# A change to a kernel

A Trainium2 kernel in raw Bass. Each change is traced through the code before it is run; then its result is given, and at the end why.

## The inputs

From the reference program:

~~~python
D_MODEL = 1024
BATCH = 1
SEQ = 2048
DEPTH = 1
CHUNK = 64
HEAD_DIM = 64
A_HEADS = 8
A_WIDTH = A_HEADS * HEAD_DIM
LEFT_CHUNKS = 8
BAND = (LEFT_CHUNKS + 1) * CHUNK
MAX_REL = 128
B_HEADS = 4
B_QK_DIM = HEAD_DIM
B_V_DIM = 2 * HEAD_DIM
B_WIDTH = B_HEADS * B_V_DIM
MIX_WIDTH = A_WIDTH + B_WIDTH
IN_WIDTH = 3 * A_WIDTH + 2 * (B_HEADS * 2 * B_QK_DIM) + B_WIDTH
ROPE_THETA = 500000.0
ROPE_DIM = B_QK_DIM // 4
Q_BLOCK = 128
N_EXPERTS = 32
TOP_K = 4
D_EXPERT = D_MODEL
SWIGLU_LIMIT = 7.0
SWIGLU_ALPHA = 1.702
EPS = 1e-6
NEG_INF = -1e30
N_MOD = 6
kernel_name = "hybrid_chunked_diffattn_moe_block"
_drawn_inputs = setup_inputs
def setup_inputs(seed: int = 0) -> dict:
    key = jax.random.key(seed)
    ks = jax.random.split(key, 24)
    f32 = jnp.float32
    nrm = lambda k, shp, sc: jax.random.normal(k, shp, f32) * sc
    x = nrm(ks[0], (BATCH, SEQ, D_MODEL), 1.0)
    c = nrm(ks[1], (BATCH, D_MODEL), 1.0)
    offset = jax.random.randint(ks[2], (BATCH, 1), 0, SEQ, dtype=jnp.int32)
    positions = (jnp.arange(SEQ, dtype=jnp.int32)[None, :] + offset).astype(jnp.int32)
    return {
        "x": x,
        "c": c,
        "positions": positions,
        "w_ada": nrm(ks[3], (DEPTH, D_MODEL, N_MOD * D_MODEL), 0.5 * D_MODEL ** -0.5),
        "b_ada": nrm(ks[4], (DEPTH, N_MOD * D_MODEL), 0.02),
        "g_mix_norm": 1.0 + nrm(ks[5], (DEPTH, D_MODEL), 0.02),
        "w_in": nrm(ks[6], (DEPTH, D_MODEL, IN_WIDTH), D_MODEL ** -0.5),
        "rel_bias": nrm(ks[7], (DEPTH, A_HEADS, 2 * MAX_REL + 1), 0.5),
        "lambda_q1": nrm(ks[8], (DEPTH, B_QK_DIM), 0.1),
        "lambda_k1": nrm(ks[9], (DEPTH, B_QK_DIM), 0.1),
        "lambda_q2": nrm(ks[10], (DEPTH, B_QK_DIM), 0.1),
        "lambda_k2": nrm(ks[11], (DEPTH, B_QK_DIM), 0.1),
        "g_subln": 1.0 + nrm(ks[12], (DEPTH, B_V_DIM), 0.02),
        "w_out": nrm(ks[13], (DEPTH, MIX_WIDTH, D_MODEL), MIX_WIDTH ** -0.5),
        "g_ffn_norm": 1.0 + nrm(ks[14], (DEPTH, D_MODEL), 0.02),
        "w_router": nrm(ks[15], (DEPTH, D_MODEL, N_EXPERTS), D_MODEL ** -0.5),
        "b_router": nrm(ks[16], (DEPTH, N_EXPERTS), 0.01),
        "w_gate_up": nrm(ks[17], (DEPTH, N_EXPERTS, D_MODEL, 2 * D_EXPERT), D_MODEL ** -0.5),
        "b_gate_up": nrm(ks[18], (DEPTH, N_EXPERTS, 2 * D_EXPERT), 0.02),
        "w_down": nrm(ks[19], (DEPTH, N_EXPERTS, D_EXPERT, D_MODEL), D_EXPERT ** -0.5),
        "b_down": nrm(ks[20], (DEPTH, N_EXPERTS, D_MODEL), 0.02),
        "g_final": 1.0 + nrm(ks[21], (D_MODEL,), 0.02),
    }
def setup_inputs(seed=0):
    import zlib
    import numpy as np
    out = dict(_drawn_inputs(seed))
    spreads = {}
    factors = {'g_mix_norm': 8.0,
     'rel_bias': 3.832,
     'lambda_q1': 4.527,
     'lambda_k1': 8.0,
     'lambda_q2': 200.0,
     'g_subln': 21.577,
     'g_ffn_norm': 3.436,
     'b_router': 4.693,
     'b_gate_up': 8.0,
     'b_down': 39.611,
     'g_final': 20.142,
     'lambda_k2': 3.482}
    for name, (base, spread) in spreads.items():
        noise = np.random.default_rng([zlib.crc32(name.encode()), seed]).standard_normal(out[name].shape)
        drawn = base * np.exp(spread * noise) if base else spread * noise
        out[name] = __import__('jax').numpy.asarray(drawn.astype(out[name].dtype))
    for name, factor in factors.items():
        out[name] = (out[name] * factor).astype(out[name].dtype)
    return out
~~~

## The kernel

This version passes the check below. Parts that the changes do not touch are left out, as marked.

~~~python
from contextlib import ExitStack
import numpy as np
import concourse.bass as bass
from concourse import mybir
P = 128
D = 1024
KT = D // P
SEQ = 2048
NT = SEQ // P
NG4 = SEQ // 512
NMOD = 6
HD = 64
# ... lines 13 to 18 left out
BAND_T = 5
BAND = BAND_T * P
MAX_REL = 128
RELW = 2 * MAX_REL + 1
# ... lines 23 to 30 stand in the diff
NEG = -1e30
LAM0 = 0.8 - 0.6
ROPE_HALF = 8
SCALE = HD ** -0.5
F32 = mybir.dt.float32
F32R = mybir.dt.float32r
I32 = mybir.dt.int32
# ... lines 38 to 41 left out
class Chain:
    def __init__(self, eng, sem, base=0):
        self.eng, self.sem, self.base, self.n = eng, sem, base, 0
# ... lines 45 to 48 left out
    def link(self, ins):
        self.add(ins)
        self.eng.wait_ge(self.sem, self.base + self.n)
def hold(eng, started, *waits):
    values = [(s, v if isinstance(v, int) else eng.to_reg(v)) for s, v in waits]
    eng.wait_ge(started, 1)
    for s, v in values:
        eng.wait_ge(s, v)
def build_program(nc, io):
    with ExitStack() as top:
        persistent = top
        def sb(ctx, name, shape, dt=F32):
            return ctx.enter_context(nc.sbuf_tensor(name, shape, dt))
        taken = []
        def sem(name):
            taken.append(nc.alloc_semaphore(name=name))
            return taken[-1]
        bank = [top.enter_context(nc.psum_tensor(f"bank{i}", [P, 512], F32)) for i in range(8)]
        ident = sb(persistent, "ident", [P, P])
        loaded = sem("constants_loaded")
        mod_d, o_d, acc_d, h2_d, list_d, toe_d = (
# ... lines 70 to 74 left out
        table = sb(persistent, "tile_table", [1, 128], I32)
# ... lines 76 to 86 left out
def stage1(nc, io, sb, sem, bank, ident, loaded, mod_d, toe_d, hT, cosT, sinT, rot):
    NCH = NMOD * D // 512
    with ExitStack() as ctx:
# ... lines 90 to 108 left out
        kh = sb(ctx, "kh", [P, SEQ])
# ... lines 110 to 126 left out
        xt_mm = sem("x_transposed")
# ... lines 128 to 133 left out
        pch = sem("stage1_pool_chain")
        toe_out = sem("toeplitz_stored")
        bias_out = sem("bias_tiles_stored")
        with nc.Block() as block:
            @block.sync
            def _(sp):
# ... lines 140 to 159 left out
            def _(pe):
                pe.wait_ge(c_rdy, 1)
                for n in range(NCH):
# ... lines 163 to 165 left out
                    for k in range(KT):
                        mm = pe.matmul(bank[n % 2][0:1, :], cact[:, k:k + 1], wada[:, n % 2, k, :],
                                       start=(k == 0), stop=(k == KT - 1))
                    mm.then_inc(m_mm, 1)
                    if n < 4:
                        pe.wait_ge(m_add, n + 1)
                        for j in range(4):
                            mm = pe.matmul(bank[2][:, 4 * n + j:4 * n + j + 1],
# ... lines 174 to 298 left out
def stage2(nc, io, sb, sem, bank, ident, o_d, toe_d, hT, cosT, sinT, rot):
    with ExitStack() as ctx:
# ... lines 301 to 308 left out
        PT = sb(ctx, "PT", [P, 4, 512])
# ... lines 310 to 321 left out
        go = sem("stage2_go")
        sconst = sem("stage2_constants")
        lamch, lam_dots, lam_exp = sem("lambda_chain"), sem("lambda_dots"), sem("lambda_exponentials")
        for group in ("A", "B"):
# ... lines 326 to 427 left out
            with nc.Block() as block:
# ... lines 429 to 548 left out
                def _(pool):
# ... lines 550 to 560 left out
                def _(dve):
# ... lines 562 to 574 left out
                    with dve.Fori(0, UNITS) as u:
                        ch = Chain(dve, s["dch"], u * PER)
                        for n in range(8):
                            cols = slice(n % 4 * 512, (n % 4 + 1) * 512)
                            raw, tmp = PT[:, n % 2, :], PT[:, 2 + n % 2, :]
# ... lines 580 to 591 left out
                        for step in range(NT + 1):
                            if step < NT:
# ... lines 594 to 598 left out
                                for c in range(2):
                                    for j, (kt, n) in enumerate(pieces):
# ... lines 601 to 608 left out
                                        cs = (kt - k0) * P
# ... lines 610 to 645 left out
def half(t):
# ... lines 647 to 650 left out
def stage3(nc, io, sb, sem, bank, ident, mod_d, o_d, acc_d, h2_d, list_d, table):
    with ExitStack() as ctx:
# ... lines 653 to 664 left out
        sq = sb(ctx, "sq3", [P, D])
# ... lines 666 to 672 left out
        iota = sb(ctx, "iota_e", [P, NE])
# ... lines 674 to 680 left out
        ex = sb(ctx, "ex", [P, 2, TOPK])
        es = sb(ctx, "es", [P, 2])
        oh = sb(ctx, "oh", [P, 2, TOPK, NE])
        M = sb(ctx, "M", [P, 2, NE])
        macc = sb(ctx, "macc", [P, NE])
        base = sb(ctx, "base", [P, 2, NE])
        ohs = sb(ctx, "ohs", [P, TOPK, NE])
# ... lines 688 to 696 stand in the diff
            "go", "constants_in", "weights_in", "oT_product", "oT_copied", "mix_product",
            "x1_ready", "squares_summed", "h2_ready", "h2T_product", "h2T_copied", "logits_product",
            "logits_copied", "exponentials", "max_negated", "onehots_ready", "ranks_product", "counts_added",
            "slots_ready", "pads_ready", "pool_chain", "prefilled",
# ... lines 701 to 703 left out
        o_in, x_in, acc_out, h2_out, scat = (
            [sem(f"s3_{n}{i}") for i in range(2)] for n in ("o_in", "x_in", "acc_stored", "h2_stored", "scattered"))
        NEARLY, NF, NM, NB = 7, 4, 5, 6
        with nc.Block() as block:
            @block.sync
            def _(sp):
                sp.dma_start(wout[:, :, :], io["w_out"].rearrange("(k p) n -> p k n", p=P)).then_inc(win, 16)
                for dst, src in ((gtm, mod_d[:, 2 * D:3 * D]), (sh2, mod_d[:, 3 * D:4 * D]),
                                 (g2s, mod_d[:, 4 * D:5 * D]), (g2, io["g_ffn_norm"])):
                    sp.dma_start(dst[:, :], src.broadcast_to([P, D])).then_inc(cin, 16)
                sp.dma_start(gsub[:, :], io["g_subln"].broadcast_to([P, P])).then_inc(cin, 16)
                sp.dma_start(br[:, :], io["b_router"].broadcast_to([P, NE])).then_inc(cin, 16)
                sp.dma_start(iota[:, :], io["iota_e"].broadcast_to([P, NE])).then_inc(cin, 16)
                sp.dma_start(eoff[:, :], io["expert_offset"].broadcast_to([P, NE])).then_inc(cin, 16)
                sp.dma_start(tri[:, :], io["tri"]).then_inc(cin, 16)
# ... lines 719 to 729 left out
            def _(pe):
                pe.wait_ge(cin, 176)
                pe.wait_ge(ini, 3)
                def step(t, b, early, front, middle, back):
                    if front:
                        pe.wait_ge(o_in[b], 16 * half(t - b) + 16)
                        pe.wait_ge(on_ok, B_HEADS * (t + 1))
                        for h in range(2):
                            wait(pe, oT_ev, 2 * t - 1 + h)
                            for j in range(4):
                                k = 4 * h + j
                                mm = pe.transpose(bank[h][:, j * P:(j + 1) * P], ot[:, b, k * P:(k + 1) * P],
# ... lines 742 to 745 left out
                        for h in range(2):
                            wait(pe, x1_ok, 2 * t - 1 + h)
                            for k in range(KT):
                                mm = pe.matmul(bank[2 + h][:, :], oT[:, b, k, :], wout[:, k, h * 512:(h + 1) * 512],
                                               start=(k == 0), stop=(k == KT - 1))
                            mm.then_inc(mix_mm, 1)
                    if middle:
                        c, tm = 1 - b, t - 1
                        pe.wait_ge(h2_ok, tm + 1)
                        for h in range(2):
                            wait(pe, hT_ev, 2 * tm - 1 + h)
                            for j in range(4):
                                k = 4 * h + j
                                mm = pe.transpose(bank[4 + h][:, j * P:(j + 1) * P], h2[:, c, k * P:(k + 1) * P],
# ... lines 760 to 763 left out
                        for k in range(KT):
                            mm = pe.matmul(bank[6][:, 0:NE], h2T[:, c, k, :], wr[:, k, :],
# ... lines 766 to 778 left out
            def _(act):
                def step(t, b, early, front, middle, back):
# ... lines 781 to 789 left out
                    if front:
                        act.wait_ge(x1_ok, 2 * t + 2)
                        wait(act, h2_ok, t)
                        act.activation(sq[:, :], xt[:, b, :], ACT.Square, accum_out=st[:, 0:1]).then_inc(sq_ok, 1)
                        act.wait_ge(ms_ok, t + 1)
                        act.activation(st[:, 2:3], st[:, 1:2], ACT.Sqrt).then_inc(rt_ok, 1)
                    if middle:
                        c, tm = 1 - b, t - 1
                        for h in range(2):
                            act.wait_ge(hT_mm, 2 * tm + 1 + h)
                            wait(act, lg_mm, tm - 1)
                            act.activation(h2T[:, c, 4 * h:4 * h + 4, :].rearrange("p a b -> p (a b)"),
                                           bank[4 + h][:, :], ACT.Copy).then_inc(hT_ev, 1)
                        act.wait_ge(nv_ok, tm + 1)
                        act.activation(ex[:, c, :], v8[:, c, 0:TOPK], ACT.Exp, bias=nv[:, c:c + 1],
                                       accum_out=es[:, c:c + 1]).then_inc(ex_ok, 1)
                pipelined(act, step)
            @block.gpsimd
            def _(pool):
# ... lines 809 to 822 stand in the diff
                        hold(pool, go, (x1_ok, 2 * t + 2))
                        pool.dma_start(acc_d[bass.ds(t * P, P), :], xt[:, b, :]).then_inc(acc_out[b], 16)
                        hold(pool, go, (h2_ok, t + 1))
                        pool.dma_start(h2_d[bass.ds(t * P, P), :], h2[:, b, :]).then_inc(h2_out[b], 16)
                    if back:
                        tb = t - 2
                        hold(pool, go, (slot_ok, tb + 1))
                        for k in range(TOPK):
# ... lines 831 to 834 left out
                for b in range(2):
                    pool.wait_ge(acc_out[b], 8 * NT)
                    pool.wait_ge(h2_out[b], 8 * NT)
                    pool.wait_ge(scat[b], 8 * NT * TOPK)
            @block.vector
            def _(dve):
                dve.wait_ge(cin, 176)
                dve.memset(ones[:, :], 1.0).then_inc(ini, 1)
                dve.memset(macc[:, :], 0.0).then_inc(ini, 1)
                dve.sem_inc(macc_ok, 1)
                dve.tensor_scalar(g2s[:, :], g2s[:, :], 1.0, None, ALU.add).then_inc(ini, 1)
                dve.wait_ge(ini, 3)
# ... lines 847 to 853 stand in the diff
                        c = 1 - b
                        dve.wait_ge(o_in[c], 16 * half(t + 1 - c) + 16)
                        heads = ot[:, c, AW:D].rearrange("p (h d) -> p h d", h=B_HEADS)
                        ch.link(dve.tensor_scalar(osq[:, 0, :, :], heads, -2.0 ** 100, 2.0 ** 100, ALU.max, ALU.min))
                        ch.link(dve.scalar_tensor_tensor(osq[:, 1, :, :], osq[:, 0, :, :], 2.0 ** -80,
                                                         osq[:, 0, :, :], ALU.mult, ALU.mult))
                        ch.link(dve.tensor_reduce(hs[:, 0, :], osq[:, 1, :, :], AX, ALU.add))
                        ch.link(dve.tensor_scalar(hs[:, 3, :], hs[:, 0, :], 2.0 ** 48, 2.0 ** -40, ALU.is_le, ALU.mult))
# ... lines 862 to 866 left out
                        for h in range(B_HEADS):
                            dve.scalar_tensor_tensor(heads[:, h, :], heads[:, h, :], hs[:, 4, h:h + 1], gsub[:, :],
                                                     ALU.mult, ALU.mult).then_inc(on_ok, 1)
                        assert ch.n == NEARLY
                    if front:
                        ch = Chain(dve, chf, t * NF)
                        dve.wait_ge(x_in[b], 16 * half(t - b) + 16)
                        for h in range(2):
                            cs = slice(h * 512, (h + 1) * 512)
# ... lines 876 to 908 left out
                    if back:
                        tb = t - 2
                        ch = Chain(dve, chb, tb * NB)
                        wait(dve, scat[b], 16 * TOPK * half(tb - b))
# ... lines 913 to 915 left out
                        ch.link(dve.tensor_tensor(base[:, b, :], bank[7][:, 0:NE], eoff[:, :], ALU.add))
                        ch.link(dve.tensor_scalar(tokc[:, :], tokc[:, :], float(P), None, ALU.add))
                        dve.tensor_tensor(macc[:, :], macc[:, :], M[:, b, :], ALU.add).then_inc(macc_ok, 1)
                        for k in range(TOPK):
                            ch.link(dve.tensor_tensor_reduce(ohs[:, k, :], oh[:, b, k, :], base[:, b, :], 1.0, 0.0,
                                                             ALU.mult, ALU.add, slotf[:, b, k:k + 1]))
                        dve.tensor_copy(slot[:, b, :], slotf[:, b, :]).then_inc(slot_ok, 1)
                        assert ch.n == NB
# ... lines 924 to 1142 stand in the diff
    with ExitStack() as ctx:
        xf = sb(ctx, "xf", [P, R, D])
        yf = sb(ctx, "yf", [P, R, D])
        sq = sb(ctx, "sq5", [P, D])
# ... lines 1147 to 1151 left out
        cin, ss_ok, f_ok, vch, ms_ok, rt_ok = (sem(f"s5_{n}") for n in (
            "gain_in", "squares_summed", "result_ready", "vector_chain", "mean_square", "root"))
        x_in, f_out = ([sem(f"s5_{n}{i}") for i in range(R)] for n in ("rows_in", "result_stored"))
        with nc.Block() as block:
            @block.sync
            def _(sp):
                sp.dma_start(gf[:, :], io["g_final"].broadcast_to([P, D])).then_inc(cin, 16)
                with sp.Fori(0, NT // R) as i:
                    for j in range(R):
                        sp.wait_ge(f_ok, R * i)
                        sp.dma_start(xf[:, j, :], acc_d[bass.ds((i * R + j) * P, P), :]).then_inc(x_in[j], 16)
            @block.scalar
            def _(act):
# ... lines 1165 to 1172 left out
            def _(dve):
# ... lines 1174 to 1186 left out
            def _(pool):
# ... lines 1188 to 1194 left out
def shape_constants():
# ... lines 1196 to 1198 left out
    for base in (0, HD):
        for f in range(ROPE_HALF):
            lo, hi = base + f, base + ROPE_HALF + f
# ... lines 1202 to 1211 left out
def kernel(**inputs):
# ... lines 1213 to 1215 left out
    arrays = {
        "x": g["x"][0],
        "c_col": np.ascontiguousarray(g["c"].reshape(KT, P).T),
        "g_mix_col": np.ascontiguousarray(g["g_mix_norm"].reshape(KT, P).T),
        "positions": g["positions"],
        "w_ada": g["w_ada"][0], "b_ada": g["b_ada"],
        "w_in": g["w_in"][0],
        "rel_rev": np.ascontiguousarray(g["rel_bias"][0, :, ::-1]),
        "lambdas": np.concatenate([g["lambda_q1"], g["lambda_k1"], g["lambda_q2"], g["lambda_k2"]]),
        "g_subln": g["g_subln"],
# ... lines 1226 to 1232 stand in the diff
    }
    nc = _bacc.Bacc("TRN2", target_bir_lowering=False, num_devices=1)
    io = {n: nc.dram_tensor(f"in_{n}", a.shape, mybir.dt.from_np(a.dtype), kind="ExternalInput").ap()
          for n, a in arrays.items()}
    for n, shape in (("mod_scratch", (1, NMOD * D)), ("o_scratch", (SEQ, D)), ("acc_scratch", (ROWS, D)),
                     ("h2_scratch", (ROWS, D)), ("list_scratch", (NE * CAP, 2)), ("toe_scratch", (A_HEADS, TOE)),
                     ("bias_scratch", (A_HEADS, P, TOE))):
        io[n] = nc.dram_tensor(n, shape, F32, kind="Internal").ap()
    io["out"] = nc.dram_tensor("out_0", (SEQ, D), F32, kind="ExternalOutput").ap()
# ... lines 1242 to 1244 left out
~~~

## The check

Each version is built for the chip and then run in the instruction-level simulator with its race detector on. The run must end, and the outputs must be finite and agree with the reference within bounds. A version can fail by a data race, a semaphore race, a deadlock, NaN or inf, wrong values, a read of memory that it has not written, or a refusal by the build. The simulator fills memory that was never written with NaN and refuses most reads of bytes that still belong to an earlier tile.

## Change 1, to the kernel above

~~~diff
--- before.py
+++ after.py
@@ -23,8 +23,10 @@
 TOE = BAND + P - 1
 NE = 32
 TOPK = 4
-CAP = SEQ
-ROWS = SEQ + P
+TOK = 320
+CAP = -(-SEQ // TOK) * TOK + TOK
+PADS = CAP * NE // P
+ROWS = SEQ + PADS
 ALPHA = 1.702
 LIMIT = 7.0
 EPS = 1e-6
@@ -688,9 +690,8 @@
         slotf = sb(ctx, "slotf", [P, 2, TOPK])
         slot = sb(ctx, "slot", [P, 2, TOPK], I32)
         pay = sb(ctx, "pay", [P, 2, TOPK, 2])
-        padl = sb(ctx, "padl", [P, CAP * NE // P, 2])
+        padl = sb(ctx, "padl", [P, PADS, 2])
         cnt = sb(ctx, "cnt", [P, 4, NE])
-        cnti = sb(ctx, "cnti", [P, NE], I32)
         (go, cin, win, oT_mm, oT_ev, mix_mm, x1_ok, sq_ok, h2_ok, hT_mm, hT_ev, lg_mm, lg_ok,
          ex_ok, nv_ok, oh_ok, rk_mm, macc_ok, slot_ok, pads, pch, pref, ini, chf, chm,
          chb, che, cmm, tab_ok, on_ok, ms_ok, rt_ok, oms_ok, ort_ok, che1) = (sem(f"s3_{n}") for n in (
@@ -809,14 +810,14 @@
                 ch = Chain(pool, pch)
                 padi = padl[:, :, :].bitcast(I32)
                 ch.link(pool.memset(padl[:, :, :], 0.0))
-                pool.iota(padi[:, :, 0].rearrange("p (a b) -> p a b", b=P), [[0, CAP * NE // P // P], [1, P]],
-                          base=SEQ, channel_multiplier=0).then_inc(pads, 1)
+                pool.iota(padi[:, :, 0], [[1, PADS]], base=SEQ, channel_multiplier=0).then_inc(pads, 1)
                 ch.link(pool.memset(sq[:, :], 0.0))
-                pool.dma_start(acc_d[SEQ:ROWS, :], sq[:, :]).then_inc(pref, 16)
-                pool.dma_start(h2_d[SEQ:ROWS, :], sq[:, :]).then_inc(pref, 16)
+                for dst in (acc_d, h2_d):
+                    for i in range(PADS // P):
+                        pool.dma_start(dst[SEQ + i * P:SEQ + (i + 1) * P, :], sq[:, :]).then_inc(pref, 16)
                 pool.wait_ge(pads, 1)
                 pool.dma_start(list_d.rearrange("(p a) b -> p a b", p=P), padl[:, :, :]).then_inc(pref, 16)
-                pool.wait_ge(pref, 48)
+                pool.wait_ge(pref, 16 * (1 + 2 * PADS // P))
                 pool.sem_inc(go, 1)
                 def step(t, b, early, front, middle, back):
                     if front:
@@ -847,7 +848,7 @@
                 dve.tensor_tensor(g2[:, :], g2[:, :], g2s[:, :], ALU.mult).then_inc(ini, 1)
                 dve.tensor_scalar(gsub[:, :], gsub[:, :], 1.0 - LAM0, None, ALU.mult).then_inc(ini, 1)
                 dve.wait_ge(ini, 5)
-                dve.wait_ge(pref, 48)
+                dve.wait_ge(pref, 16 * (1 + 2 * PADS // P))
                 def step(t, b, early, front, middle, back):
                     if early:
                         ch = Chain(dve, che1, (t + 1) * NEARLY)
@@ -924,219 +925,299 @@
                 pipelined(dve, step)
                 ch = Chain(dve, che)
                 dve.wait_ge(cmm, 1)
-                ch.link(dve.tensor_scalar(cnt[:, 0, :], bank[7][:, 0:NE], float(P - 1), None, ALU.add))
-                ch.link(dve.tensor_copy(cnti[:, :], cnt[:, 0, :]))
-                ch.link(dve.tensor_scalar(cnti[:, :], cnti[:, :], 7, None, ALU.arith_shift_right))
-                ch.link(dve.tensor_copy(cnt[:, 1, :], cnti[:, :]))
-                ch.link(dve.tensor_scalar(cnt[:, 1, :], cnt[:, 1, :], 1.0, None, ALU.max))
+                ch.link(dve.tensor_copy(cnt[:, 0, :], bank[7][:, 0:NE]))
+                ch.link(dve.memset(cnt[:, 1, :], 1.0))
+                for j in range(1, CAP // TOK):
+                    ch.link(dve.scalar_tensor_tensor(cnt[:, 1, :], cnt[:, 0, :], float(j * TOK), cnt[:, 1, :],
+                                                     ALU.is_gt, ALU.add))
                 ch.link(dve.tensor_tensor_scan(cnt[:, 2, :], ones[:, 0:NE], cnt[:, 1, :], 0.0, ALU.mult, ALU.add))
                 ch.link(dve.tensor_tensor(cnt[:, 3, :], cnt[:, 2, :], cnt[:, 1, :], ALU.subtract))
                 ch.link(dve.tensor_copy(table[0:1, 0:NE], cnt[0:1, 1, :]))
                 ch.link(dve.tensor_copy(table[0:1, NE:2 * NE], cnt[0:1, 3, :]))
                 ch.link(dve.tensor_copy(table[0:1, 2 * NE:2 * NE + 1], cnt[0:1, 2, NE - 1:NE]))
 def stage4(nc, io, sb, sem, bank, ident, mod_d, acc_d, h2_d, list_d, table):
+    RAW, SPL = 3, 3
+    UPT, PPT = 12, 6
+    MT = D // P
+    subs = [(s, min(P, TOK - s * P)) for s in range(-(-TOK // P))]
+    NS = len(subs)
+    NX = 2 * NS
     with ExitStack() as ctx:
-        wgu = sb(ctx, "wgu", [P, 2, KT, 2 * D])
-        wd = sb(ctx, "wd", [P, KT, D])
-        bgu = sb(ctx, "bgu", [P, 2 * D])
+        raw = sb(ctx, "raw", [P, RAW, 2, KT, 256])
+        hi = [sb(ctx, f"w_hi{i}", [P, 2048], F32R) for i in range(SPL)]
+        lo = [sb(ctx, f"w_lo{i}", [P, 2048], F32R) for i in range(SPL)]
+        xg = sb(ctx, "xg", [P, NS, D])
+        x_hi = sb(ctx, "x_hi", [P, KT, TOK], F32R)
+        x_lo = sb(ctx, "x_lo", [P, KT, TOK], F32R)
+        a_hi = sb(ctx, "a_hi", [P, MT, TOK], F32R)
+        a_lo = sb(ctx, "a_lo", [P, MT, TOK], F32R)
+        a = sb(ctx, "a", [P, 2, TOK])
+        gate = sb(ctx, "gate", [P, TOK])
+        sig = sb(ctx, "sig", [P, TOK])
+        up = sb(ctx, "up", [P, TOK])
+        bgu = sb(ctx, "bgu", [P, NE * 2 * MT])
+        bcur = sb(ctx, "bcur", [P, 2 * MT])
         bd = sb(ctx, "bd", [P, D])
         gtf = sb(ctx, "gtf", [P, D])
-        xg = sb(ctx, "xg", [P, D])
-        xT = sb(ctx, "xT", [P, KT, P])
-        gate = sb(ctx, "gate", [P, 512])
-        sig = sb(ctx, "sig", [P, 512])
-        up = sb(ctx, "up", [P, 512])
-        a = sb(ctx, "a", [P, D])
-        aT = sb(ctx, "aT", [P, KT, P])
-        y = sb(ctx, "y", [P, D])
-        idn = sb(ctx, "idn", [P, 2])
-        idc = sb(ctx, "idc", [P, 2])
+        y = sb(ctx, "y", [P, NS, D])
+        idn = sb(ctx, "idn", [P, NS, 2])
+        idc = sb(ctx, "idc", [P, NS, 2])
         pidx = sb(ctx, "pidx", [P, 1])
-        (go, cin, wd_in, bg_in, bd_in, gu_mm, g_ev, tx_mm, tx_ev, a_ok, ta_mm, ta_ev, y_mm, y_ok,
-         li, xg_in, sc, idc_ok, sig_ok, gate_ok, gch, pch, tab) = (sem(f"s4_{n}") for n in (
-            "go", "constants_in", "down_in", "bias_gu_in", "bias_d_in", "gate_up_product",
-            "gate_up_read", "x_transposed", "xT_copied", "act_ready", "act_transposed", "aT_copied",
-            "down_product", "y_ready", "list_in", "rows_gathered", "scattered", "ids_current",
-            "sigmoid_ready", "gate_ready", "vector_chain", "pool_chain", "tab"))
-        gu_in = [sem(f"s4_gate_up_in{i}") for i in range(2)]
-        NG = 6
+        (go, cin, bd_in, gu_mm, g_ev, tx_mm, xhi_ok, xlo_ok, a_ok, ahi_ok, alo_ok, dn_mm, yb_ok, y_ok,
+         hi_ok, lo_ok, li, xg_in, sc, idc_ok, sig_ok, gch, bc_ok, pch,
+         cleared) = (sem(f"s4_{n}") for n in (
+            "go", "constants_in", "bias_down_in", "gate_up_product", "gate_up_read", "x_transposed",
+            "x_high", "x_low", "act_ready", "act_high", "act_low", "down_product", "down_read", "y_ready",
+            "weights_high", "weights_low", "list_in", "rows_gathered", "scattered", "ids_current",
+            "sigmoid_ready", "vector_chain", "bias_current", "pool_chain", "rows_cleared"))
+        raw_in = [sem(f"s4_raw_in{i}") for i in range(RAW)]
+        NG = 2 * MT
+        LO0 = 2 * RAW
         def expert_tiles(eng, e):
-            n = eng.value_load(table[0:1, bass.ds(e, 1)], min_val=1, max_val=CAP // P)
-            b = eng.value_load(table[0:1, bass.ds(e + NE, 1)], min_val=0, max_val=TOPK * NT + NE)
+            n = eng.value_load(table[0:1, bass.ds(e, 1)], min_val=1, max_val=CAP // TOK)
+            b = eng.value_load(table[0:1, bass.ds(e + NE, 1)], min_val=0, max_val=TOPK * SEQ // TOK + NE)
             return n, b
+        def over_tiles(eng, tile):
+            with eng.Fori(0, NE) as e:
+                n, before = expert_tiles(eng, e)
+                with eng.Fori(0, n) as r:
+                    tile(e, r, before + r)
+        def total_tiles(eng):
+            return eng.value_load(table[0:1, 2 * NE:2 * NE + 1], min_val=NE, max_val=TOPK * SEQ // TOK + NE)
+        def split_views(u):
+            slot, half_ = (u // 2) % RAW, u % 2
+            h, l = hi[u % SPL], lo[u % SPL]
+            if u < MT:
+                src = raw[:, slot, :, :, half_ * P:(half_ + 1) * P].rearrange("p o k n -> p (o k) n")
+                return src, h[:, :].rearrange("p (a n) -> p a n", n=P), l[:, :].rearrange("p (a n) -> p a n", n=P)
+            src = raw[:, slot, half_, :, :].rearrange("p k n -> p (k n)")
+            return src, h[:, :], l[:, :]
+        def raw_arrived(eng, u, g):
+            p = u // 2
+            eng.wait_ge(raw_in[p % RAW], 32 * (2 * g + p // RAW) + 32)
         with nc.Block() as block:
             @block.sync
             def _(sp):
+                def load_pair(e, p, g):
+                    sp.wait_ge(lo_ok, UPT * g + 2 * p + 2)
+                    slot = p % RAW
+                    if p < 4:
+                        for o in range(2):
+                            c0 = o * D + p * 256
+                            sp.dma_start(raw[:, slot, o, :, :], io["w_gate_up"][bass.ds(e, 1), :, c0:c0 + 256]
+                                         .rearrange("o (k p) n -> p (o k) n", p=P)).then_inc(raw_in[slot], 16)
+                    else:
+                        for kh in range(2):
+                            sp.dma_start(raw[:, slot, kh, :, :].rearrange("p k n -> p (k n)")
+                                         .rearrange("p (k n) -> p k n", n=512),
+                                         io["w_down"][bass.ds(e, 1), kh * 512:(kh + 1) * 512,
+                                                      (p - 4) * 512:(p - 3) * 512]
+                                         .rearrange("o (k p) n -> p (o k) n", p=P)).then_inc(raw_in[slot], 16)
+                def tile(e, r, g):
+                    for p in range(PPT):
+                        load_pair(e, p, g)
+                        if p == 0:
+                            sp.wait_ge(y_ok, NX * g)
+                            sp.dma_start(bd[:, :], io["b_down"][bass.ds(e, 1), :].broadcast_to([P, D])).then_inc(bd_in, 16)
+                sp.dma_start(bgu[:, :], io["b_gate_up_col"]).then_inc(cin, 16)
                 sp.dma_start(gtf[:, :], mod_d[:, 5 * D:6 * D].broadcast_to([P, D])).then_inc(cin, 16)
                 sp.dma_start(pidx[:, :], io["partition_index"]).then_inc(cin, 16)
-                def load_gu(e, b):
-                    sp.dma_start(wgu[:, b, :, :], io["w_gate_up"][bass.ds(e, 1), :, :]
-                                 .rearrange("o (k p) n -> p (o k) n", p=P)).then_inc(gu_in[b], 16)
-                def load_down(e):
-                    before = sp.value_load(table[0:1, bass.ds(e + NE, 1)], min_val=0, max_val=TOPK * NT + NE)
-                    sp.wait_ge(g_ev, 4 * before)
-                    sp.dma_start(bgu[:, :], io["b_gate_up"][bass.ds(e, 1), :].broadcast_to([P, 2 * D])).then_inc(bg_in, 16)
-                    sp.wait_ge(y_mm, 2 * before)
-                    sp.dma_start(wd[:, :, :], io["w_down"][bass.ds(e, 1), :, :]
-                                 .rearrange("o (k p) n -> p (o k) n", p=P)).then_inc(wd_in, 16)
-                    sp.wait_ge(y_ok, 2 * before)
-                    sp.dma_start(bd[:, :], io["b_down"][bass.ds(e, 1), :].broadcast_to([P, D])).then_inc(bd_in, 16)
-                load_gu(0, 0)
-                with sp.Fori(0, NE // 2 - 1) as i:
-                    for b in range(2):
-                        load_down(2 * i + b)
-                        load_gu(2 * i + b + 1, 1 - b)
-                load_down(NE - 2)
-                load_gu(NE - 1, 1)
-                load_down(NE - 1)
+                over_tiles(sp, tile)
+                total = total_tiles(sp)
+                for p in range(2):
+                    load_pair(NE - 1, p, total)
             @block.tensor
             def _(pe):
-                def transpose_x(g, h, slot):
-                    pe.wait_ge(xg_in, 16 * g + 16)
-                    for j in range(4):
-                        k = 4 * h + j
-                        mm = pe.transpose(bank[slot][:, j * P:(j + 1) * P], xg[:, k * P:(k + 1) * P], ident[:, :])
+                def transpose_x(g, j):
+                    s, h = j // 2, j % 2
+                    if not (isinstance(g, int) and j == 0):
+                        pe.wait_ge(xlo_ok, NX * g + j)
+                    for i in range(4):
+                        k = 4 * h + i
+                        mm = pe.transpose(bank[7][:, i * P:(i + 1) * P], xg[:, s, k * P:(k + 1) * P], ident[:, :])
                     mm.then_inc(tx_mm, 1)
-                def transpose_a(g, h, slot):
-                    pe.wait_ge(a_ok, 2 * g + h + 1)
-                    for j in range(4):
-                        k = 4 * h + j
-                        mm = pe.transpose(bank[slot][:, j * P:(j + 1) * P], a[:, k * P:(k + 1) * P], ident[:, :])
-                    mm.then_inc(ta_mm, 1)
-                def down(g, half, c, first, last):
-                    for j in range(4):
-                        k = 4 * half + j
-                        mm = pe.matmul(bank[4 + c][:, :], aT[:, k, :], wd[:, k, c * 512:(c + 1) * 512],
-                                       start=first and j == 0, stop=last and j == 3)
-                    if last:
-                        mm.then_inc(y_mm, 1)
-                def tile(i, b, g):
-                    e = 2 * i + b
-                    pe.wait_ge(gu_in[b], 16 * i + 16)
-                    pe.wait_ge(tx_ev, 2 * g + 2)
-                    for q in range(4):
-                        h, u = q // 2, q % 2
-                        if q == 0:
-                            pe.wait_ge(g_ev, 4 * g)
-                        c0 = u * D + h * 512
-                        for k in range(KT):
-                            mm = pe.matmul(bank[q][:, :], xT[:, k, :], wgu[:, b, k, c0:c0 + 512],
-                                           start=(k == 0), stop=(k == KT - 1))
-                        mm.then_inc(gu_mm, 1)
-                    transpose_a(g, 0, 6)
-                    transpose_x(g + 1, 0, 7)
-                    pe.wait_ge(wd_in, 16 * e + 16)
-                    pe.wait_ge(ta_ev, 2 * g + 1)
-                    pe.wait_ge(y_ok, 2 * g)
-                    down(g, 0, 0, True, False)
-                    transpose_x(g + 1, 1, 6)
-                    pe.wait_ge(tx_ev, 2 * g + 3)
-                    transpose_a(g, 1, 7)
-                    down(g, 0, 1, True, False)
-                    pe.wait_ge(ta_ev, 2 * g + 2)
-                    down(g, 1, 0, False, True)
-                    down(g, 1, 1, False, True)
-                transpose_x(0, 0, 7)
-                transpose_x(0, 1, 6)
-                with pe.Fori(0, NE // 2) as i:
-                    for b in range(2):
-                        n, before = expert_tiles(pe, 2 * i + b)
-                        with pe.Fori(0, n) as r:
-                            tile(i, b, before + r)
+                def tile(e, r, g):
+                    pe.wait_ge(xlo_ok, NX * g + NX)
+                    for m in range(MT):
+                        pe.wait_ge(lo_ok, UPT * g + m + 1 + LO0)
+                        if m >= 2:
+                            pe.wait_ge(g_ev, 2 * MT * g + 2 * (m - 2) + 2)
+                        for o in range(2):
+                            out = bank[2 * (m % 2) + o][:, 0:TOK]
+                            for k in range(KT):
+                                at = slice((o * KT + k) * P, (o * KT + k + 1) * P)
+                                pe.matmul(out, hi[m % SPL][:, at], x_hi[:, k, :], start=(k == 0), stop=False)
+                                pe.matmul(out, hi[m % SPL][:, at], x_lo[:, k, :], start=False, stop=False)
+                                mm = pe.matmul(out, lo[m % SPL][:, at], x_hi[:, k, :], start=False,
+                                               stop=(k == KT - 1))
+                            mm.then_inc(gu_mm, 1)
+                    pe.wait_ge(xg_in, 16 * NS * g + 32 * NS)
+                    for c in range(2):
+                        for kh in range(2):
+                            d = 2 * c + kh
+                            u = MT + d
+                            pe.wait_ge(lo_ok, UPT * g + u + 1 + LO0)
+                            if c == 0:
+                                pe.wait_ge(alo_ok, MT * g + 4 * kh + 4)
+                            for s, rows in subs:
+                                if d == 2:
+                                    pe.wait_ge(yb_ok, NX * g + s + 1)
+                                tk = slice(s * P, s * P + rows)
+                                out = bank[4 + s][0:rows, :]
+                                for i in range(4):
+                                    k, at = 4 * kh + i, slice(i * 512, (i + 1) * 512)
+                                    pe.matmul(out, a_hi[:, k, tk], hi[u % SPL][:, at], start=(kh == 0 and i == 0),
+                                              stop=False)
+                                    pe.matmul(out, a_hi[:, k, tk], lo[u % SPL][:, at], start=False, stop=False)
+                                    mm = pe.matmul(out, a_lo[:, k, tk], hi[u % SPL][:, at], start=False,
+                                                   stop=(kh == 1 and i == 3))
+                                mm.then_inc(dn_mm, 1)
+                                if c == 0:
+                                    transpose_x(g + 1, NS * kh + s)
+                pe.wait_ge(xg_in, 16 * NS)
+                for j in range(NX):
+                    transpose_x(0, j)
+                over_tiles(pe, tile)
             @block.scalar
             def _(act):
-                def copy_x(g, h, slot):
-                    act.wait_ge(tx_mm, 2 * g + 1 + h)
-                    act.activation(xT[:, 4 * h:4 * h + 4, :].rearrange("p a b -> p (a b)"), bank[slot][:, :],
-                                   ACT.Copy).then_inc(tx_ev, 1)
-                def copy_a(g, h, slot):
-                    act.wait_ge(ta_mm, 2 * g + 1 + h)
-                    act.activation(aT[:, 4 * h:4 * h + 4, :].rearrange("p a b -> p (a b)"), bank[slot][:, :],
-                                   ACT.Copy).then_inc(ta_ev, 1)
-                def tile(g):
-                    for h in range(2):
-                        act.wait_ge(gate_ok, 2 * g + h + 1)
+                def split_hi(u, g):
+                    raw_arrived(act, u, g)
+                    src, h, _ = split_views(u)
+                    act.activation(h, src, ACT.Copy).then_inc(hi_ok, 1)
+                def split_next(u, g):
+                    if u < MT:
+                        act.wait_ge(gu_mm, 2 * MT * g + 2 * u + 2)
+                    else:
+                        act.wait_ge(dn_mm, 4 * NS * g + NS * (u - MT + 1))
+                    split_hi((u + SPL) % UPT, g + (u + SPL) // UPT)
+                def x_high(g, j):
+                    (s, rows), h = subs[j // 2], j % 2
+                    act.wait_ge(tx_mm, NX * g + j + 1)
+                    act.activation(x_hi[:, 4 * h:4 * h + 4, s * P:s * P + rows],
+                                   bank[7][:, :].rearrange("p (k n) -> p k n", n=P)[:, :, 0:rows],
+                                   ACT.Copy).then_inc(xhi_ok, 1)
+                def tile(e, r, g):
+                    for m in range(MT):
+                        act.wait_ge(g_ev, 2 * MT * g + 2 * m + 1)
                         act.activation(sig[:, :], gate[:, :], ACT.Sigmoid, scale=ALPHA).then_inc(sig_ok, 1)
-                    copy_a(g, 0, 6)
-                    copy_x(g + 1, 0, 7)
-                    copy_x(g + 1, 1, 6)
-                    copy_a(g, 1, 7)
-                copy_x(0, 0, 7)
-                copy_x(0, 1, 6)
-                with act.Fori(0, NE) as e:
-                    n, before = expert_tiles(act, e)
-                    with act.Fori(0, n) as r:
-                        tile(before + r)
+                        split_next(m, g)
+                        act.wait_ge(a_ok, MT * g + m + 1)
+                        act.activation(a_hi[:, m, :], a[:, m % 2, :], ACT.Copy).then_inc(ahi_ok, 1)
+                    for d in range(4):
+                        if d < 2:
+                            for s in range(NS):
+                                x_high(g + 1, NS * d + s)
+                        split_next(MT + d, g)
+                for u in range(SPL):
+                    split_hi(u, 0)
+                for j in range(NX):
+                    x_high(0, j)
+                over_tiles(act, tile)
             @block.vector
             def _(dve):
-                def tile(e, g):
+                def split_lo(u, g):
+                    dve.wait_ge(hi_ok, UPT * g + u + 1)
+                    src, h, l = split_views(u)
+                    dve.tensor_tensor(l, src, h, ALU.subtract).then_inc(lo_ok, 1)
+                def split_next(u, g):
+                    split_lo((u + SPL) % UPT, g + (u + SPL) // UPT)
+                def x_low(g, j):
+                    (s, rows), h = subs[j // 2], j % 2
+                    dve.wait_ge(xhi_ok, NX * g + j + 1)
+                    dst = (slice(None), slice(4 * h, 4 * h + 4), slice(s * P, s * P + rows))
+                    dve.tensor_tensor(x_lo[dst], bank[7][:, :].rearrange("p (k n) -> p k n", n=P)[:, :, 0:rows],
+                                      x_hi[dst], ALU.subtract).then_inc(xlo_ok, 1)
+                def act_low(g, m):
+                    dve.wait_ge(ahi_ok, MT * g + m + 1)
+                    dve.tensor_tensor(a_lo[:, m, :], a[:, m % 2, :], a_hi[:, m, :],
+                                      ALU.subtract).then_inc(alo_ok, 1)
+                def result(g, c, s, rows):
+                    cs = slice(c * 512, (c + 1) * 512)
+                    dve.wait_ge(dn_mm, 4 * NS * g + 2 * NS * c + NS + s + 1)
+                    dve.tensor_tensor(y[0:rows, s, cs], bank[4 + s][0:rows, :], bd[0:rows, cs],
+                                      ALU.add).then_inc(yb_ok, 1)
+                    dve.wait_ge(yb_ok, NX * g + NS * c + s + 1)
+                    dve.scalar_tensor_tensor(y[0:rows, s, cs], y[0:rows, s, cs], idc[0:rows, s, 1:2],
+                                             gtf[0:rows, cs], ALU.mult, ALU.mult).then_inc(y_ok, 1)
+                def tile(e, r, g):
                     ch = Chain(dve, gch, g * NG)
-                    dve.wait_ge(bg_in, 16 * e + 16)
-                    for h in range(2):
-                        cs = slice(h * 512, (h + 1) * 512)
-                        dve.wait_ge(gu_mm, 4 * g + 2 * h + 1)
-                        dve.tensor_tensor(gate[:, :], bank[2 * h][:, :], bgu[:, cs], ALU.add).then_inc(g_ev, 1)
-                        dve.wait_ge(g_ev, 4 * g + 2 * h + 1)
-                        dve.tensor_scalar(gate[:, :], gate[:, :], LIMIT, None, ALU.min).then_inc(gate_ok, 1)
-                        dve.wait_ge(gu_mm, 4 * g + 2 * h + 2)
-                        dve.tensor_tensor(up[:, :], bank[2 * h + 1][:, :], bgu[:, D + h * 512:D + (h + 1) * 512],
-                                          ALU.add).then_inc(g_ev, 1)
-                        dve.wait_ge(g_ev, 4 * g + 2 * h + 2)
-                        ch.link(dve.tensor_scalar(up[:, :], up[:, :], -LIMIT, LIMIT, ALU.max, ALU.min))
-                        dve.wait_ge(sig_ok, 2 * g + h + 1)
+                    dve.tensor_copy(bcur[:, :], bgu[:, bass.ds(e * 2 * MT, 2 * MT)]).then_inc(bc_ok, 1)
+                    dve.wait_ge(bc_ok, g + 1)
+                    for m in range(MT):
+                        dve.wait_ge(gu_mm, 2 * MT * g + 2 * m + 1)
+                        dve.tensor_scalar(gate[:, :], bank[2 * (m % 2)][:, 0:TOK], bcur[:, m:m + 1], LIMIT, ALU.add,
+                                          ALU.min).then_inc(g_ev, 1)
+                        dve.wait_ge(gu_mm, 2 * MT * g + 2 * m + 2)
+                        dve.tensor_scalar(up[:, :], bank[2 * (m % 2) + 1][:, 0:TOK], bcur[:, MT + m:MT + m + 1], -LIMIT,
+                                          ALU.add, ALU.max).then_inc(g_ev, 1)
+                        dve.wait_ge(g_ev, 2 * MT * g + 2 * m + 2)
+                        ch.link(dve.tensor_scalar(up[:, :], up[:, :], LIMIT, 1.0, ALU.min, ALU.add))
+                        if m:
+                            act_low(g, m - 1)
+                        split_next(m, g)
+                        dve.wait_ge(sig_ok, MT * g + m + 1)
                         ch.link(dve.tensor_tensor(gate[:, :], gate[:, :], sig[:, :], ALU.mult))
-                        dve.wait_ge(ta_mm, 2 * g + h)
-                        dve.scalar_tensor_tensor(a[:, cs], up[:, :], 1.0, gate[:, :], ALU.add,
-                                                 ALU.mult).then_inc(a_ok, 1)
-                        dve.wait_ge(a_ok, 2 * g + h + 1)
-                    dve.wait_ge(bd_in, 16 * e + 16)
-                    dve.wait_ge(idc_ok, g + 1)
-                    dve.wait_ge(sc, 16 * g + 16)
-                    for c in range(2):
-                        cs = slice(c * 512, (c + 1) * 512)
-                        dve.wait_ge(y_mm, 2 * g + c + 1)
-                        ch.link(dve.tensor_tensor(y[:, cs], bank[4 + c][:, :], bd[:, cs], ALU.add))
-                        dve.scalar_tensor_tensor(y[:, cs], y[:, cs], idc[:, 1:2], gtf[:, cs], ALU.mult,
-                                                 ALU.mult).then_inc(y_ok, 1)
+                        dve.tensor_tensor(a[:, m % 2, :], up[:, :], gate[:, :], ALU.mult).then_inc(a_ok, 1)
+                        dve.wait_ge(a_ok, MT * g + m + 1)
+                    act_low(g, MT - 1)
+                    dve.wait_ge(bd_in, 16 * g + 16)
+                    dve.wait_ge(idc_ok, NS * g + NS)
+                    dve.wait_ge(sc, 16 * NS * g + 16 * NS)
+                    for d in range(4):
+                        for s, rows in subs:
+                            if d % 2 == 1:
+                                result(g, d // 2, s, rows)
+                            if d < 2:
+                                x_low(g + 1, NS * d + s)
+                        split_next(MT + d, g)
                     assert ch.n == NG
-                dve.wait_ge(cin, 32)
-                dve.memset(y[:, :], 0.0).then_inc(go, 1)
-                with dve.Fori(0, NE) as e:
-                    n, before = expert_tiles(dve, e)
-                    with dve.Fori(0, n) as r:
-                        tile(e, before + r)
+                dve.sem_inc(lo_ok, LO0)
+                dve.wait_ge(cin, 48)
+                dve.memset(xg[:, :, :], 0.0).then_inc(cleared, 1)
+                dve.wait_ge(cleared, 1)
+                dve.memset(y[:, :, :], 0.0).then_inc(go, 1)
+                for u in range(SPL):
+                    split_lo(u, 0)
+                for j in range(NX):
+                    x_low(0, j)
+                over_tiles(dve, tile)
             @block.gpsimd
             def _(pool):
-                pool.wait_ge(cin, 32)
-                pool.memset(idc[:, :], 0.0).then_inc(pch, 1)
+                pool.wait_ge(cin, 48)
+                pool.memset(idc[:, :, :], 0.0).then_inc(pch, 1)
                 pool.wait_ge(pch, 1)
-                pool.tensor_scalar(idc[:, 0:1].bitcast(I32), pidx[:, 0:1], float(SEQ), None, ALU.add).then_inc(pch, 1)
-                hold(pool, go, (pch, 2))
+                for s in range(NS):
+                    pool.tensor_scalar(idc[:, s, 0:1].bitcast(I32), pidx[:, 0:1], float(SEQ + s * P), None,
+                                       ALU.add).then_inc(pch, 1)
+                hold(pool, go, (pch, 1 + NS))
                 def scatter():
-                    pool.indirect_dma_start(acc_d, bass.IndirectOffsetOnAxis(ap=idc[:, 0:1].bitcast(I32), axis=0),
-                                            y[:, :], None, compute_op=ALU.add).then_inc(sc, 16)
+                    for s, rows in subs:
+                        pool.indirect_dma_start(
+                            acc_d, bass.IndirectOffsetOnAxis(ap=idc[0:rows, s, 0:1].bitcast(I32), axis=0),
+                            y[0:rows, s, :], None, compute_op=ALU.add).then_inc(sc, 16)
                 def gather():
-                    pool.indirect_dma_start(xg[:, :], None, h2_d, bass.IndirectOffsetOnAxis(
-                        ap=idn[:, 0:1].bitcast(I32), axis=0)).then_inc(xg_in, 16)
+                    for s, rows in subs:
+                        pool.indirect_dma_start(xg[0:rows, s, :], None, h2_d, bass.IndirectOffsetOnAxis(
+                            ap=idn[0:rows, s, 0:1].bitcast(I32), axis=0)).then_inc(xg_in, 16)
                 def tile(e, r, g):
-                    pool.dma_start(idn[:, :], list_d[bass.ds(e * CAP + r * P, P), :]).then_inc(li, 16)
-                    hold(pool, go, (li, 16 * g + 16), (tx_mm, 2 * g))
+                    for s, rows in subs:
+                        pool.dma_start(idn[0:rows, s, :],
+                                       list_d[bass.ds(e * CAP + r * TOK + s * P, rows), :]).then_inc(li, 16)
+                    hold(pool, go, (li, 16 * NS * g + 16 * NS), (tx_mm, NX * g))
                     gather()
-                    hold(pool, go, (y_ok, 2 * g))
+                    hold(pool, go, (y_ok, NX * g))
                     scatter()
-                    hold(pool, go, (sc, 16 * g + 16), (xg_in, 16 * g + 16))
-                    pool.tensor_copy(idc[:, :], idn[:, :]).then_inc(idc_ok, 1)
-                    hold(pool, go, (idc_ok, g + 1))
-                with pool.Fori(0, NE) as e:
-                    n, before = expert_tiles(pool, e)
-                    with pool.Fori(0, n) as r:
-                        tile(e, r, before + r)
-                total = pool.value_load(table[0:1, 2 * NE:2 * NE + 1], min_val=NE, max_val=TOPK * NT + NE)
-                hold(pool, go, (tx_mm, 2 * total))
+                    hold(pool, go, (sc, 16 * NS * g + 16 * NS), (xg_in, 16 * NS * g + 16 * NS))
+                    for s, rows in subs:
+                        pool.tensor_copy(idc[0:rows, s, :], idn[0:rows, s, :]).then_inc(idc_ok, 1)
+                    hold(pool, go, (idc_ok, NS * g + NS))
+                over_tiles(pool, tile)
+                total = total_tiles(pool)
+                hold(pool, go, (tx_mm, NX * total))
                 gather()
-                hold(pool, go, (y_ok, 2 * total))
+                hold(pool, go, (y_ok, NX * total))
                 scatter()
-                hold(pool, go, (sc, 16 * total + 16), (xg_in, 16 * total + 16))
+                hold(pool, go, (sc, 16 * NS * total + 16 * NS), (xg_in, 16 * NS * total + 16 * NS))
                 pool.sem_inc(go, 1)
 def stage5(nc, io, sb, sem, acc_d):
     R = 4
@@ -1226,7 +1307,8 @@
         "w_out": g["w_out"][0],
         "g_ffn_norm": g["g_ffn_norm"],
         "w_router": g["w_router"][0], "b_router": g["b_router"],
-        "w_gate_up": g["w_gate_up"][0], "b_gate_up": g["b_gate_up"][0],
+        "w_gate_up": g["w_gate_up"][0],
+        "b_gate_up_col": np.ascontiguousarray(g["b_gate_up"][0].reshape(NE * 2 * D // P, P).T),
         "w_down": g["w_down"][0], "b_down": g["b_down"][0],
         "g_final": g["g_final"][None, :],
         **shape_constants(),
~~~

### Trace

1. The hunks, in order.
   - Constants: `TOK = 320`, CAP = 7·320+320 = 2560, PADS = 2560·32/128 = 640, ROWS = 2688.
   - Stage 3 buffers: `padl` becomes [P,640,2] and `cnti` goes.
   - Stage 3 pool: a new iota, ten zero-fill DMAs, and a wait on `pref` for 16·11 = 176.
   - Stage 3 vector: the same `pref` wait.
   - Table: the tile count is formed by comparisons.
   - Stage 4: rewritten with 320-token tiles, hi/lo F32R splits, three raw slots, banks 0–3 (gate/up), 4–6 (down), 7 (transposes), and a new semaphore set.
   - Host: `b_gate_up_col` is [128, 512].

2. Pads. `pool.iota(padi[:, :, 0], [[1, PADS]], base=SEQ, channel_multiplier=0)` gives 2048..2687 in every partition. With `(p a) b`, list row i holds 2048 + i mod 640. Can a tile repeat a pad index? A tile is 320 consecutive list rows starting at 2560e+320r, so its pads are distinct mod 640. This matters because the Trainium skill's DMA page says a repeated scatter index loses addends. The first scatter uses 2048 + s·128 + p, at most 2367, also distinct. Rows 2048..2687 are zeroed by five 128-row DMAs for each of `acc_d` and `h2_d`, and ROWS covers them. The `pref` total is 10+1 DMAs, or 176, as waited.

3. Table. cnt1 = 1 + Σ_{j=1..7}(count > 320j). A count of 0 gives 1, 320 gives 1, 321 gives 2 and 2048 gives 7, within `max_val` 8. The total is at most 25+32 = 57, the stated bound. Expert e's last tile ends at row 2240, below 2560. The line that fills `expert_offset` is left out; nothing printed contradicts e·CAP.

4. Space in stage 4, bytes per partition: raw 49152, hi and lo 49152, xg 12288, x and a hi/lo 40960, a 2560, gate/sig/up 3840, bgu 2048, bcur 64, bd and gtf 8192, y 12288, small ones about 100. The sum is about 180.6 KB, plus ident and table at 1 KB. That is well below the roughly 208 KiB usable. The 25 names match the 25 strings, counted off.

5. Raw slots. Pair p of tile g waits `lo_ok` ≥ 12g+2p+2, and `dve.sem_inc(lo_ok, LO0)` seeds 6. At g=0, pairs 0, 1 and 2 need 2, 4 and 6, so they start at once; pair 3 needs 8, which means units 0 and 1 are split and slot 0 is free. For g=1, pair 0 needs 14, so eight units are done, pair 3 (units 6, 7) included, and slot 0 is free. Each pair adds 32 to `raw_in[slot]`, and a slot is used twice per tile, so the wait 32·(2g+p//3)+32 can be met only by that pair. Both DMAs of a pair share the semaphore, but the full sum is waited for.

6. Layout. Unit u<8 takes columns (u//2)·256+(u%2)·128 = 128u of gate (o=0) and up (o=1). `p o k n -> p (o k) n` merges, since o steps 2048 = 8·256. PE's offset (o·8+k)·128 agrees. Unit 8+d uses pair 4+c and half kh, with d=2c+kh, and PE's `at` i·512 is row block 4kh+i. `b_gate_up_col` column 16e+j is gate for j<8 and up above, as `bcur[:, m]` and `bcur[:, MT + m]` read it.

7. Reuse of hi/lo. Units go into slot u%3, and 12%3=0 keeps this across tiles. ACT writes unit u+3 after `gu_mm` 16g+2u+2, or `dn_mm` 12g+3(d+1). PE has then finished reading both hi and lo of unit u. DVE writes lo only after `hi_ok`, which follows that wait. Issue order on both engines is units 0,1,2, then 3..14 per tile, matching 12g+u+1.

8. PSUM. Gate/up bank 2(m%2)+o is rewritten at m≥2 after `g_ev` 16g+2(m-2)+2. For m=0 of tile g+1 there is no such wait; does it race with the read of m=6? PE earlier waited `alo_ok` 8g+8, and DVE issues act_low 7 after those reads and a wait on their completion, so it closes. Banks 4–6: d=2 waits `yb_ok` 6g+s+1. At d=0 of the next tile, `alo_ok` 8(g+1)+4 comes after tile g's results on DVE. Bank 7: a transpose waits `xlo_ok` for the previous chunk, and DVE reads it after `xhi_ok`, so ACT and DVE never overlap. Each bank holds one open group, and the transposes interleaved with the down groups go to bank 7.

9. Activation buffers. `a[:, m%2, :]` is rewritten at m+2; act_low(m) ran in iteration m+1, and a later `a_ok` wait on the same in-order DVE follows it. `sig` is rewritten after `a_ok`, `gate` after `sig_ok` and `a_ok`. `a_hi` of the next tile follows ACT's own `dn_mm` 12g+12 wait. `x_hi` of g+1 follows `gu_mm` 16g+16 and `tx_mm`. The formula holds: min(gate+b, 7), and up clamped to ±7 then plus 1.
   `g_ev` rises twice without a DVE wait on `g_ev` between, and ACT waits for the odd count. VectorE's queue is strict FIFO by the Trainium skill's PSUM page, and the up instruction also waits for a later `gu_mm`; the gate's count therefore comes first.

10. Deadlock. Does the SP stop on `y_ok` 6g, after pair 0 of tile g, starve tile g−1? DVE in tile g−1 needs unit 0 at d=1 and unit 1 at d=2, both in pair 0, loaded before that stop. Unit 2 (pair 1) is needed only after the d=3 results. On ACT it is likewise last. So `y_ok` reaches 6g and SP goes on. PE at d=0 needs x_low of chunk j−1, which DVE gives before its split of unit 11; that split needs ACT after `dn_mm` +3, which comes after ACT's three x_high. No cycle appears.
    PE's `xg_in` 48g+96 needs gather g+1, which waits only `tx_mm` 6(g+1), already done for x of g, and the idc copy of g. DVE's `sc` 48g+48 needs only `y_ok` 6g.
    End: SP loads pairs 0 and 1 for `total`, covering units 0..2, and pool does one extra gather. Both match the extra work of the last tile.

11. First reads. The 64-row third gather leaves xg rows 64–127 unwritten by DMA, while the transpose reads all 128. `dve.memset(xg[:, :, :], 0.0)` ends before `go`, and pool holds on `go`. y is zeroed before the first scatter. `idn` rows past 64 at s=2 are never read. idn is reloaded only after `idc_ok` 3g+3 and the gather's full count. bd is replaced only after all six results.
    The three scatters in flight touch disjoint rows: one expert's tokens are distinct. Successive tiles are ordered by `sc`.

12. Operand legality. All matmuls have both operands F32R, N is 320 or 512, and outputs fit one bank; the 64-column case starts at partition 0. GpSimd touches only SBUF, and DVE ops have at most one PSUM tensor input. The split's rounding relies on ACT writing an F32R tile; the Trainium skill does not say how it rounds. The lo term is formed from the stored hi, so the three products keep the main precision either way.

13. Nothing found leads to a failure. The riskiest new access is raw-slot reuse behind the seeded `lo_ok`, closed by `sp.wait_ge(lo_ok, UPT * g + 2 * p + 2)`. Residual doubt lies in F32R rules and in precision. The forecast is a pass.

Verdict before the run: it passes the check (chance of passing: 80 in 100).

### Result

The version passed the check.

## Why change 1 passed

A near version failed with a semaphore race:

~~~text
SemaphoreRace: DVE (I-7513) waits for semaphore $121 s3_prefilled >= 48, which can be met by Pool (I-7326) (incremented it to 16), Pool (I-7327) (incremented it to 32), Pool (I-7328) (incremented it to 48) and also by Pool (I-7334) (incremented it to 144), Pool (I-7335) (incremented it to 160), Pool (I-7337) (incremented it to 176): on hardware the wait may pass after either.
~~~

From that version to this one (the hunks that bear on the fault; 5 others are left out):

~~~diff
--- before.py
+++ after.py
@@ -849,5 +849,5 @@
                 dve.tensor_scalar(gsub[:, :], gsub[:, :], 1.0 - LAM0, None, ALU.mult).then_inc(ini, 1)
                 dve.wait_ge(ini, 5)
-                dve.wait_ge(pref, 48)
+                dve.wait_ge(pref, 16 * (1 + 2 * PADS // P))
                 def step(t, b, early, front, middle, back):
                     if early:
~~~

Every zero-fill and the pad-list store count on one semaphore, `pref`, with no order among their increments, so a wait is sound only at the full total. Two loops of `PADS // P` = 5 transfers plus the `list_d` store make 11 DMAs, or 176.

The near version already had this fill, as its message shows `s3_prefilled` reaching 176. Its vector engine still had `dve.wait_ge(pref, 48)`, the total of the old three DMAs. The message names it: I-7513 waits for 48, which I-7326 to I-7328 can meet, and also I-7334, I-7335 and I-7337. The rule behind the message, among DMA increments: one that a wait does not count must be ordered after the wait or after the increments that it counts. The Trainium skill's DMA page agrees, since DMAs in flight together on one semaphore may fill a count before a given one has landed.

Here `dve.wait_ge(pref, 16 * (1 + 2 * PADS // P))` gives 176, which needs all 11. It also guards memory. The fills read `sq`, and the scalar engine overwrites `sq` after `act.wait_ge(x1_ok, 2 * t + 2)`, whose increments the vector engine likely gives after this wait (those lines are left out). An early pass could then copy non-zero bytes into the pad rows; not run. In the kernel before the change, 48 was itself the full total.

The trace in hindsight. The forecast was right. Step 2 decided it: "10+1 DMAs, or 176, as waited", with step 1 listing the same wait on the vector engine. Step 13 ranked raw-slot reuse as the riskiest access, while the near version's run broke on `pref`.

False: step 10, "needs only `y_ok` 6g". Pool first holds on `li` at 48g+48 and `tx_mm` at 6g and issues the gather; both are reachable, so its conclusion stands. Also false in step 10: gather g+1 "waits only" `tx_mm` 6(g+1) and the idc copy of g; inside the loop its hold also takes `li` at 48g+96, likewise reachable. False: step 4, "small ones about 100"; `idn`, `idc` and `pidx` are 24+24+4 = 52 bytes.

Step 9's `g_ev` order rests on FIFO issue plus a `gu_mm` that may already be met. The pass settles F32R acceptance and precision for the check, not the chip. Step 3 left the `expert_offset` fill unseen.

To carry over. When a change adds DMAs that increment a shared semaphore, recompute the full total and check every engine's wait on it, not just the issuing engine's.
